# A change to a kernel

A Trainium2 kernel in raw Bass. Each change is traced through the code before it is run; then its result is given, and at the end why.

## The inputs

From the reference program:

~~~python
D_MODEL = 2048
BATCH = 1
SEQ = 256
DEPTH = 1
DEC_BATCH = 8
DEC_SEQ = 1
PAST_LEN = 256
PAGE_SIZE = 128
MIX_WIDTH = D_MODEL
ATT_WIDTH = MIX_WIDTH // 2
CONV_WIDTH = MIX_WIDTH - ATT_WIDTH
V_DIM = 128
N_ATT_HEADS = ATT_WIDTH // V_DIM
QK_HALF = V_DIM // 2
QK_DIM = 2 * QK_HALF
CONV_K = 3
N_GROUPS = 4
EXPERTS_PER_GROUP = 8
N_EXPERTS = N_GROUPS * EXPERTS_PER_GROUP
TOP_K = 2
D_EXPERT = D_MODEL // 4
MOE_BLOCK = 128
Q_BLOCK = 128
EPS = 1e-6
IN_COLS = 3 * ATT_WIDTH + 3 * CONV_WIDTH
kernel_name = "hybrid_diffattn_shortconv_hiermoe_step"
_drawn_inputs = setup_inputs
def setup_inputs(seed: int = 0) -> dict:
    key = jax.random.key(seed)
    ks = jax.random.split(key, 26)
    f32 = jnp.float32
    def nrm(k, shape, scale):
        return jax.random.normal(k, shape, f32) * scale
    n_pages = PAST_LEN // PAGE_SIZE
    n_used = DEC_BATCH * n_pages
    n_pool = n_used + max(1, n_used // 4)
    page_table = jax.random.permutation(ks[5], n_pool)[:n_used].reshape(DEC_BATCH, n_pages).astype(jnp.int32)
    return {
        "x_prompt": nrm(ks[0], (BATCH, SEQ, D_MODEL), 1.0),
        "x_sample": nrm(ks[1], (DEC_BATCH, DEC_SEQ, D_MODEL), 1.0),
        "cache_k": nrm(ks[2], (DEPTH, n_pool, PAGE_SIZE, N_ATT_HEADS, QK_DIM), 1.0),
        "cache_v": nrm(ks[3], (DEPTH, n_pool, PAGE_SIZE, N_ATT_HEADS, V_DIM), 1.0),
        "state_conv": nrm(ks[4], (DEPTH, DEC_BATCH, CONV_K - 1, CONV_WIDTH), 1.0),
        "page_table": page_table,
        "norm_mix": 1.0 + nrm(ks[6], (DEPTH, D_MODEL), 0.02),
        "w_in": nrm(ks[7], (DEPTH, D_MODEL, IN_COLS), D_MODEL ** -0.5),
        "g_q": 1.0 + nrm(ks[8], (DEPTH, QK_HALF), 0.02),
        "g_k": 1.0 + nrm(ks[9], (DEPTH, QK_HALF), 0.02),
        "lam_q1": nrm(ks[10], (DEPTH, QK_HALF), 0.1),
        "lam_k1": nrm(ks[11], (DEPTH, QK_HALF), 0.1),
        "lam_q2": nrm(ks[12], (DEPTH, QK_HALF), 0.1),
        "lam_k2": nrm(ks[13], (DEPTH, QK_HALF), 0.1),
        "g_sub": 1.0 + nrm(ks[14], (DEPTH, V_DIM), 0.02),
        "conv_w": nrm(ks[15], (DEPTH, CONV_K, CONV_WIDTH), CONV_K ** -0.5),
        "w_out": nrm(ks[16], (DEPTH, MIX_WIDTH, D_MODEL), MIX_WIDTH ** -0.5),
        "norm_ffn": 1.0 + nrm(ks[17], (DEPTH, D_MODEL), 0.02),
        "w_router_group": nrm(ks[18], (DEPTH, D_MODEL, N_GROUPS), D_MODEL ** -0.5),
        "b_router_group": nrm(ks[19], (DEPTH, N_GROUPS), 0.01),
        "w_router_expert": nrm(ks[20], (DEPTH, D_MODEL, N_EXPERTS), D_MODEL ** -0.5),
        "b_router_expert": nrm(ks[21], (DEPTH, N_EXPERTS), 0.01),
        "w_gate": nrm(ks[22], (DEPTH, N_EXPERTS, D_MODEL, D_EXPERT), D_MODEL ** -0.5),
        "w_up": nrm(ks[23], (DEPTH, N_EXPERTS, D_MODEL, D_EXPERT), D_MODEL ** -0.5),
        "w_down": nrm(ks[24], (DEPTH, N_EXPERTS, D_EXPERT, D_MODEL), D_EXPERT ** -0.5),
    }
def setup_inputs(seed=0):
    import zlib
    import numpy as np
    out = dict(_drawn_inputs(seed))
    spreads = {}
    factors = {'g_q': 3.228,
     'lam_q1': 5.193,
     'g_sub': 8.403,
     'b_router_group': 4.504,
     'b_router_expert': 26.83,
     'norm_ffn': 4.018}
    for name, (base, spread) in spreads.items():
        noise = np.random.default_rng([zlib.crc32(name.encode()), seed]).standard_normal(out[name].shape)
        drawn = base * np.exp(spread * noise) if base else spread * noise
        out[name] = __import__('jax').numpy.asarray(drawn.astype(out[name].dtype))
    for name, factor in factors.items():
        out[name] = (out[name] * factor).astype(out[name].dtype)
    return out
~~~

## The kernel

This version passes the check below. Parts that the changes do not touch are left out, as marked.

~~~python
from contextlib import ExitStack
import concourse.bass as bass
from concourse import mybir
F32 = mybir.dt.float32
I32 = mybir.dt.int32
ALU = mybir.AluOpType
ACT = mybir.ActivationFunctionType
AX = mybir.AxisListType
P = 128
D = 2048
KT = D // P
SEQ = 256
NB = 8
T = SEQ + NB
TT = 3
H = 8
HD = 128
HALF = HD // 2
ATT = H * HD
CONV = D - ATT
CT = CONV // P
# ... lines 22 to 25 left out
EPG = 8
NE = GROUPS * EPG
F = D // 4
FC = F // P
# ... lines 30 to 32 left out
SLOTS = 8
UNIT = 4096
UC = UNIT // KT
TPU = UC // P
EG = 4
C = P // EG
NG = NE // EG
# ... lines 40 to 43 left out
RG = 8
# ... lines 45 to 47 left out
FRONT = ([("q", u) for u in range(4)] + [("k", u) for u in range(4)] + [("v", u) for u in range(4)]
# ... lines 49 to 55 left out
TILES = ([("q", h) for h in range(H)] + [("k", h) for h in range(H)] + [("v", h) for h in range(H)]
         + [(c, i) for i in range(CT) for c in "CXB"] + [("W", j) for j in range(KT)])
TILE_AT = {t: n for n, t in enumerate(TILES)}
BCX = 3 * H
# ... lines 60 to 62 left out
NIN = BCX + 3 * CT
HEAD0 = 2 * H + 2
SAMPLE0 = HEAD0 + 3 * H
PPU = 4
# ... lines 67 to 74 left out
LOADS = [("g", 0), ("u", 0), ("g", 1), ("u", 1), ("d", 0), ("g", 2), ("u", 2), ("d", 1), ("g", 3), ("u", 3), ("d", 2), ("d", 3)]
# ... lines 76 to 100 left out
MIX_BANKS = {(t, j): (2,) if t == 2 else (4, 5, 6, 7) for t, j in STEPS}
# ... lines 102 to 109 left out
Y_BANKS = (4, 1, 2, 0)
NY = 12
AHEAD_W = 2
HT = T // 2
KH = KT // 2
Y_TILES = [2 * i + x for i in range(KT // 2) for x in (1, 0)]
PRODUCTS = ("P1", "P2", "P5", "P6", "P3", "P7", "P4")
PRODUCT = {p: n + 1 for n, p in enumerate(PRODUCTS)}
# ... lines 118 to 126 stand in the diff
        self.eng, self.sem, self.n, self.base = eng, sem, 0, 0
    def add(self, ins):
        ins.then_inc(self.sem, 1)
        self.n += 1
    def wait(self):
        self.eng.wait_ge(self.sem, self.base + self.n)
    def do(self, ins):
        self.add(ins)
        self.wait()
def build(nc, ins, outs):
    ctx = ExitStack()
    with ctx:
        def sb(name, shape, dt=F32):
            return ctx.enter_context(nc.sbuf_tensor(name, shape, dt))
        def sem(name):
            return ctx.enter_context(nc.semaphore(name))
        ring = sb("ring", [P, SLOTS, UNIT])
        xa = sb("xa", [P, TT, D])
        bc = sb("bc", [P, 2 * KT * T])
        cat = sb("cat", [P, KT, T])
# ... lines 147 to 153 left out
        psum = ctx.enter_context(nc.psum_tensor("bank", [P, 8, 512], F32))
        bank = [psum[:, i, :] for i in range(8)]
# ... lines 156 to 167 left out
        lo, hi = slice(0, HT), slice(HT, T)
        heads, convs = slice(0, KH), slice(KH, KT)
# ... lines 170 to 172 left out
        hT = bc[:, 0:KT * T].rearrange("p (k t) -> p k t", t=T)
        qkT = bc[:, KT * T:].rearrange("p (k t) -> p k t", t=T)
        vrow = xa[:, 0, :].rearrange("p (t c) -> p t c", t=2)
        qrows = xa[0:NB, 0, 0:ATT]
        tmp = xa[:, 1:3, :].rearrange("p a n -> p (a n)")
# ... lines 178 to 180 left out
        sq = [tmp[:, 1296 + T * i:1296 + T * i + T] for i in range(2)]
        diff = tmp[:, 1824:2208]
        diffT = tmp[:, 2208:2592]
        rstd = [tmp[:, 1824 + T * i:1824 + T * i + T] for i in range(2)]
# ... lines 185 to 212 left out
        gqk = piece(2)
# ... lines 214 to 219 left out
        lamraw = ring[:, SLOTS - 1, 256:256 + 4 * HALF]
        lamprod = ring[:, SLOTS - 1, 512:512 + HALF]
        sqjunk = ring[:, SLOTS - 2, 0:D]
        spread = ring[:, SLOTS - 2, D:D + TT * P].rearrange("p (t c) -> p t c", t=TT)
        rstdB = ring[:, SLOTS - 3, D:D + T]
        sqjunk2 = ring[:, SLOTS - 3, 0:P]
        token_sums = ring[:, SLOTS - 3, P:P + NB]
        cold = ring[:, SLOTS - 3, 2 * P:3 * P]
# ... lines 228 to 233 stand in the diff
        s2 = xa[:, 2, 0:KH * HT].rearrange("p (k t) -> p k t", t=HT)
        s4 = xa[:, 2, KH * HT:(2 * KH - 1) * HT].rearrange("p (k t) -> p k t", t=HT)
        s4_last = bc[:, y0 + 3 * T + KH * HT:y0 + 3 * T + (KH + 1) * HT]
        S1, S2 = [s1[:, k] for k in range(KH)], [s2[:, k] for k in range(KH)]
        S4 = [s4[:, k] for k in range(KH - 1)] + [s4_last]
# ... lines 239 to 318 left out
        xT_stored = sem("xT_stored")
# ... lines 320 to 322 left out
        h_ready = sem("h_ready")
        tile_done = sem("tile_done")
        squared = sem("squared")
        summed = sem("summed")
        rooted = sem("rooted")
        qk_ready = sem("qk_ready")
# ... lines 329 to 357 left out
        s_probs = sem("s_probs")
        s_pair = sem("s_pair")
# ... lines 360 to 365 stand in the diff
        y_squared = sem("y_squared")
        sq_added = sem("sq_added")
# ... lines 368 to 431 left out
        front_at = {}
        for n, unit in enumerate(FRONT):
            front_total[slot_of(n)] += 16 * (PPU if unit[0] in ("KP", "VP") else 1)
            front_at[unit] = (slot_of(n), front_total[slot_of(n)])
        def arrived(eng, unit):
            s, value = front_at[unit]
            eng.wait_ge(slot_full[s], value)
        def quarters(u):
            w = ring[:, front_at[("W", u)][0], :].rearrange("p (k c) -> p k c", k=KT)
# ... lines 441 to 446 stand in the diff
        def used_wait(eng, n):
            kind, u = FRONT[n]
            if n + SLOTS < NFRONT and FRONT[n + SLOTS] == ("W", KT // 2 - AHEAD_W):
                eng.wait_ge(product_done, NPROD)
            elif n + SLOTS < NFRONT and FRONT[n + SLOTS] == ("W", KT // 2 - 1):
                eng.wait_ge(product_done, NPROD * 2)
# ... lines 453 to 458 stand in the diff
                eng.wait_ge(page_mul, 8 * (u + 1))
# ... lines 460 to 466 stand in the diff
            w_in = ins["w_in"].rearrange("l (k p) n -> (l p) k n", p=P)
            w_out = ins["w_out"].rearrange("l (k p) n -> (l p) k n", p=P)
# ... lines 469 to 471 left out
            for n, (kind, u) in enumerate(FRONT):
                s = slot_of(n)
                if n == 0:
                    w0 = w_in[:, :, COLUMN[kind]:COLUMN[kind] + UC]
                    to = ring[:, s, :].rearrange("p (k c) -> p k c", k=KT)
                    sp.dma_start(to[:, 0:KT // 2, :], w0[:, 0:KT // 2, :]).then_inc(w0_half, 16)
                    sp.dma_start(to[:, KT // 2:, :], w0[:, KT // 2:, :]).then_inc(slot_full[s], 16)
                    sp.dma_start(consts[:, NFIRST:], ins["consts"][:, NFIRST:]).then_inc(consts2_in, 16)
                    continue
                if n == SLOTS - 3:
                    sp.dma_start(pages[:, :], ins["page_table"].rearrange("(o b) g -> o (b g)", o=1)).then_inc(pages_in, 16)
                    sp.wait_ge(h_ready, KT)
# ... lines 484 to 510 left out
            def source(g, m):
                kind, j = LOADS[m // 2]
                src = {"g": wg, "u": wu, "d": wd}[kind][bass.ds(g, 1), :, j, (m % 2) * UNIT:(m % 2 + 1) * UNIT]
# ... lines 514 to 523 left out
            def pairs(g, it):
                for n in range(UPG // 2):
                    kind, j = LOADS[n]
# ... lines 527 to 531 left out
                    src = {"g": wg, "u": wu, "d": wd}[kind][bass.ds(g, 1), :, j, :].rearrange("o p n -> p (o n)")
# ... lines 533 to 569 left out
            with sp.Else():
                for n in range(SLOTS):
                    kind, j = LOADS[n]
# ... lines 573 to 577 left out
                    src = {"g": wg, "u": wu, "d": wd}[kind][NG - 1, :, j, :]
                    sp.dma_start(ring[:, s:s + 2, :].rearrange("p a n -> p (a n)"), src).then_inc(slot_full[s], 16)
                    sp.sem_inc(slot_full[s + 1], 16)
                for m in range(2 * SLOTS, UPG - 1):
# ... lines 582 to 587 left out
                    src = wd[NG - 1, :, EG - 1, :].rearrange("p (c d) -> p c d", c=FC)
                    to = ring[:, s:s + 2, :].rearrange("p a (c d) -> p (a c) d", c=FC // 2)
# ... lines 590 to 614 left out
        def _(pe):
# ... lines 616 to 641 left out
            pe.matmul(bank[4][:, P:2 * P], const("ones"), spread[:, 1, :], start=True, stop=True).then_inc(factors, 1)
            def bank_free(n):
# ... lines 644 to 654 stand in the diff
                    pe.wait_ge(w0_half, 16)
                else:
                    arrived(pe, unit)
                bank_free(n)
                w = ring[:, front_at[unit][0], :].rearrange("p (k c) -> p k c", k=KT)
                for k in range(KT):
                    if n == 0:
# ... lines 662 to 667 stand in the diff
            def half_sums(t):
                pe.wait_ge(squared, t + 1)
                if t == 0:
                    pe.wait_ge(consts2_in, 16)
                if t >= 1:
                    pe.wait_ge(rooted, t)
                pe.matmul(bank[3][:, 0:T], const("blk"), sq[t % 2], start=True, stop=True).then_inc(summed, 1)
# ... lines 675 to 681 stand in the diff
                    pe.wait_ge(rows_out, t)
                if t >= H:
                    for i in range(2):
                        pe.transpose(bank[4][:, i * P:i * P + P], src[:, i * P:i * P + P], ident)
                pe.transpose(bank[4][0:NB, 2 * P:3 * P], src[:, SEQ:T], ident).then_inc(rows_T, 1)
            def head_sums(h):
                pe.wait_ge(o_squared, h + 1)
                if h >= 1:
# ... lines 690 to 696 stand in the diff
                    for c in range(2):
                        half = slice(c * HALF, (c + 1) * HALF)
                        m = pe.matmul(bank[5 + c][:, b0:b0 + q1], qkT[half, h, q0:q1], qkT[half, H + h, 0:q1],
# ... lines 700 to 749 left out
                                  pick[:, h, 0:2, :], start=True, stop=True)
                m.then_inc(s_picked, 1)
# ... lines 752 to 762 stand in the diff
                    head_sums(h - 1)
                if 0 <= h < H:
# ... lines 765 to 777 left out
            def router_products(n):
# ... lines 779 to 784 left out
                pe.matmul(bank[6][c * C:(c + 1) * C, 0:T], wrv[:, j, :], yT[:, j, :], start=n < EG, stop=n >= KT - EG,
                          skip_group_check=True).then_inc(router, 1)
            turned = [0]
            def y_turn(at):
                t, g = at
                n = P if t < 2 else NB
                to = bank[Y_BANKS[turned[0] % 4]]
# ... lines 792 to 799 left out
            def product(i, name, rows, weights, to, start, end):
                for k in range(KH):
                    m = pe.matmul(bank[to][:, 0:HT], weights[:, k, :], rows[k], start=start and k == 0, stop=end and k == KH - 1,
                                  skip_group_check=True)
                m.then_inc(product_done, 1)
            def two_tiles(i):
                w = quarters(i)
                base = NPROD * i
                first = i == 0
# ... lines 809 to 875 left out
            for at in Y_ORDER:
# ... lines 877 to 881 left out
                pe.matmul(bank[3][:, 0:4 * NE], late("tri"), both4, start=True, stop=False,
                          skip_group_check=True)
                pe.wait_ge(assigned, 2)
                pe.matmul(bank[3][:, NE:(TT + 1) * NE], const("ones"), before_.rearrange("p t e -> p (t e)"), start=False, stop=True,
                          skip_group_check=True).then_inc(ranked, 1)
# ... lines 887 to 906 left out
            def first_rows(half):
                for t in range(TT):
# ... lines 909 to 911 left out
                    for c in range(4):
# ... lines 913 to 917 left out
                        m = pe.matmul(bank[(4, 6)[half]][c * C:(c + 1) * C, 0:256], lhs, rhs, start=t == 0, stop=t == TT - 1,
                                      skip_group_check=True)
# ... lines 920 to 928 left out
            def experts(it, first):
                def weights(kind, j, i):
# ... lines 931 to 1008 left out
                def end_residual(g):
                    for t in (0, 1):
                        cols = slice(1024 + g * PIECE, 1024 + (g + 1) * PIECE)
                        pe.matmul(end_bank(1, g)[:, t * PIECE:(t + 1) * PIECE], ident, xa[:, t, cols], start=t == 0, stop=False,
                                  skip_group_check=True)
# ... lines 1014 to 1134 left out
        def _(act):
# ... lines 1136 to 1151 left out
            A(sqjunk4, xa[:, 1, D // 2:], ACT.Square, accum_out=ssum[:, 3:4]).then_inc(sums1, 1)
            act.wait_ge(x_in[2], 16)
            A(sqjunk2, xs16, ACT.Square, accum_out=ssum[:, 2:3]).then_inc(sums1, 1)
# ... lines 1155 to 1163 left out
            A(cat[:, :, SEQ:T], bank[7][:, 2 * P:3 * P].rearrange("p (b k) -> p k b", k=KT), ACT.Copy).then_inc(raw_copied, 1)
# ... lines 1165 to 1171 left out
            def vec(dst, src):
                act.dma_start(dst, src).then_inc(vecs_in, 16)
# ... lines 1174 to 1185 left out
            act.dma_start(xT_dram, cat[:, :, :]).then_inc(xT_stored, 16)
            act.wait_ge(act_step, 1)
# ... lines 1188 to 1197 stand in the diff
                    act.wait_ge(qk_ready, t - 1)
# ... lines 1199 to 1205 stand in the diff
                A(vTs[:, h * NB:(h + 1) * NB], bank[t % 3][:, SEQ:T], ACT.Copy).then_inc(v_copied, 1)
            def rows_outgoing(t):
                stage, s = kvstage[t % 2], stored[t % 2]
                cols = slice((t % H) * HD, (t % H + 1) * HD)
                act.wait_ge(rows_T, t + 1)
                if t < H:
                    A(qrows[:, cols], bank[4][0:NB, 2 * P:3 * P], ACT.Copy).then_inc(rows_out, 1)
                    if t == H - 1:
                        act.wait_ge(rows_out, H)
                        act.dma_start(qrows_dram, qrows).then_inc(q_stored, 16)
                    return
                if t == H:
                    act.wait_ge(xT_stored, 16)
                if t >= H + 2:
                    act.wait_ge(s, n_stored[t % 2])
                if t == 2 * H:
                    act.wait_ge(q_stored, 16)
                if t >= 2 * H:
                    A(vrow[:, :, cols], bank[4][:, 0:2 * P].rearrange("p (t c) -> p t c", t=2), ACT.Copy).then_inc(v_rows, 1)
                else:
                    A(stage[:, 0:2 * P], bank[4][:, 0:2 * P], ACT.Copy)
                A(stage[0:NB, 2 * P:3 * P], bank[4][0:NB, 2 * P:3 * P], ACT.Copy).then_inc(rows_out, 1)
                act.wait_ge(rows_out, t + 1)
                name = "k" if t < 2 * H else "v"
                src = stage[:, 0:2 * P].rearrange("p (t c) -> p t c", t=2) if t < 2 * H else vrow[:, :, cols]
                if t >= 2 * H:
                    act.wait_ge(v_rows, t - 2 * H + 1)
                act.dma_start(outs[name + "_prompt"].rearrange("l o (t p) h d -> p (l o t) (h d)", p=P)[:, :, cols],
                              src).then_inc(s, 16)
                act.dma_start(outs[name + "_sample"].rearrange("l b o h d -> (l b o) (h d)")[:, cols],
                              stage[0:NB, 2 * P:3 * P]).then_inc(s, 16)
                n_stored[t % 2] += 32
            def head_root(h, cols=SEQ):
                act.wait_ge(o_summed, h + 1)
# ... lines 1240 to 1259 stand in the diff
                    head_root(h - 1)
                if stage == 0 and 0 <= h < H:
# ... lines 1262 to 1268 left out
                if stage == 2 and 0 <= h < H:
                    act.wait_ge(pv, h + 1)
                    A(osq, bank[7][:, 0:SEQ], ACT.Square).then_inc(o_squared, 1)
# ... lines 1272 to 1282 left out
                if n == SAMPLE0 + 3:
                    act.wait_ge(s_whole, 1)
                    A(osq[:, 0:H * NB], osamp[:, 0:H * NB], ACT.Square).then_inc(o_squared, 1)
# ... lines 1286 to 1292 stand in the diff
            act.wait_ge(stash_T, 1)
            A(outrows[0:(2 + NB) * CT, :], bank[5][0:(2 + NB) * CT, 0:P], ACT.Copy).then_inc(stash_out, 1)
# ... lines 1295 to 1302 left out
            for n, j in enumerate(Y_TILES):
# ... lines 1304 to 1306 left out
                A(sqy[n % 2] if n else sacc, yT[:, j, :], ACT.Square).then_inc(y_squared, 1)
# ... lines 1308 to 1314 left out
            for at in Y_ORDER:
# ... lines 1316 to 1320 left out
                to = (h2[:, t, :] if t < 2 else h2s).rearrange("p (c m q) -> p m c q", c=4, m=4)[:, :, :, 32 * g:32 * g + 32]
                A(to, bank[Y_BANKS[n_turned % 4]][0:n, :].rearrange("p (q m c) -> p m c q", m=4, c=4), ACT.Copy).then_inc(h2_ready, 1)
# ... lines 1323 to 1392 left out
        def _(dve):
# ... lines 1394 to 1419 left out
            V.reciprocal(rstdB[:, SEQ:T], rstdB[:, SEQ:T]).then_inc(factors_ready, 1)
# ... lines 1421 to 1423 left out
            for k in range(KT):
                if k % 4 == 0:
                    dve.wait_ge(xT_copied, 1 + k // 4)
                V.scalar_tensor_tensor(hT[:, k, :], cat[:, k, :], gmix[:, k:k + 1], rstdB, ALU.mult, ALU.mult).then_inc(h_ready, 1)
# ... lines 1428 to 1432 left out
            V.tensor_scalar(gqk[:, 0:1], gqk[:, 0:1], HALF ** -0.5, None, ALU.mult).then_inc(act_step, 1)
            st.add(V.tensor_scalar(gsub[:, 1:2], gsub[:, 0:1], 1.0 - LAM_INIT, None, ALU.mult))
            dve.wait_ge(act_step, 2)
            st.do(V.tensor_tensor(lamv[:, 2:3], lamv[:, 0:1], lamv[:, 1:2], ALU.subtract))
# ... lines 1437 to 1439 left out
            st.do(V.tensor_tensor(lamv[:, 0:1], lamv[:, 0:1], const("c0"), ALU.add))
            def normalise(t):
# ... lines 1442 to 1449 stand in the diff
                b, g = divmod(j, NPG)
                dve.wait_ge(page_mul, j + 1)
                s, _ = front_at[("KP", j // PPU)]
                src = ring[:, s, (j % PPU) * ATT:(j % PPU + 1) * ATT].rearrange("p (h c d) -> p h c d", h=H, c=2)
                V.tensor_reduce(keysc[:, g, :, :, b].rearrange("p c h -> p h c"), src, AX.X, ALU.add).then_inc(page_sum, 1)
            def head_out(h):
                dve.wait_ge(o_rooted, h + 1)
                st.do(V.reciprocal(ord_, ord_))
                V.scalar_tensor_tensor(cat[:, h, 0:SEQ], bank[7][:, 0:SEQ], gsub[:, 1:2], ord_, ALU.mult, ALU.mult
                                       ).then_inc(o_ready, 1)
            def bias_scores(i):
# ... lines 1461 to 1469 left out
                st.wait()
# ... lines 1471 to 1473 left out
            def difference(i):
# ... lines 1475 to 1477 left out
                st.do(V.reciprocal(rsum, esum))
# ... lines 1479 to 1482 left out
                st.add(V.scalar_tensor_tensor(diff[:, 0:256], prob[:, 256:512], rsum[:, 1:2], diff[:, 0:256], ALU.mult, ALU.add))
                V.scalar_tensor_tensor(diff[:, 256:384], prob[:, 640:768], rsum[:, 3:4], diff[:, 256:384], ALU.mult, ALU.add
# ... lines 1485 to 1491 stand in the diff
                tap = [convwT[:, j * CT + i:j * CT + i + 1] for j in range(3)]
# ... lines 1493 to 1496 left out
                st.do(V.scalar_tensor_tensor(conv, upad[:, 2:T + 2], tap[2], conv, ALU.mult, ALU.add))
# ... lines 1498 to 1504 stand in the diff
                V.tensor_tensor(cat[:, CT + i, :], conv, bank[n % 3][:, 0:T], ALU.mult).then_inc(conv_ready, 1)
            def self_scores():
                st.do(V.memset(selfqk, 0.0))
                for c in range(2):
                    q = slice(c * HALF, (c + 1) * HALF)
                    ins_ = V.tensor_tensor(selfqk[q, c * H * NB:(c + 1) * H * NB].rearrange("p (h b) -> p h b", h=H),
                                           qkT[q, 0:H, SEQ:T], qkT[q, H:2 * H, SEQ:T], ALU.mult)
# ... lines 1512 to 1539 left out
            def sample_whole():
                dve.wait_ge(s_picked, 1)
                st.wait()
                V.tensor_tensor(osamp[:, 0:H * NB], selfsel, bank[3][:, 0:H * NB], ALU.add).then_inc(s_whole, 1)
            def sum_weights(u, name):
                if u >= KT // 2:
                    return
                w, base = quarters(u), len(SUMS) * u
                if name == "T1":
                    arrived(dve, ("W", u))
                    if u < AHEAD_W:
                        dve.wait_ge(s_pv, NB // 2)
                    else:
                        dve.wait_ge(product_done, NPROD * (u - AHEAD_W + 1))
                else:
# ... lines 1555 to 1563 stand in the diff
                    dve.wait_ge(qk_ready, 2 * H)
                    self_scores()
# ... lines 1566 to 1591 left out
            st.wait()
# ... lines 1593 to 1599 left out
            def add_squares(n):
                dve.wait_ge(y_squared, n + 1)
                if n >= 2:
                    dve.wait_ge(sq_added, n - 1)
# ... lines 1604 to 1610 stand in the diff
            sum_rows(s2, s1, cat[:, heads, lo], ALU.subtract)
            dve.wait_ge(row_sums, 2)
            sum_rows(s4, cat[:, KH:KT - 1, lo], s2[:, 0:KH - 1], ALU.subtract)
            sum_rows(s4_last, cat[:, KT - 1, lo], s2[:, KH - 1], ALU.subtract)
            sum_rows(cat[:, heads, hi], cat[:, heads, lo], cat[:, heads, hi], ALU.subtract)
            def add_product(i, name, to, src):
                base = NPROD * i
                dve.wait_ge(product_done, base + PRODUCT[name])
                earlier = {"P2": "P1", "P3": "P6", "P7": "P5", "P4": "P7"}.get(name)
                if earlier:
                    dve.wait_ge(product_added, base + PRODUCT[earlier])
                V.tensor_tensor(to, to, src, ALU.add).then_inc(product_added, 1)
            for i in range(KT // 2):
# ... lines 1624 to 1626 left out
                even, odd = 2 * i, 2 * i + 1
# ... lines 1628 to 1748 left out
            with dve.Fori(0, npass) as r:
                with dve.Fori(0, NG) as g:
# ... lines 1751 to 1764 left out
                    def mix_adds(step):
                        t, j = step
                        to = MIX_BANKS[step]
                        dve.wait_ge(mixed, it * NSTEPS + (NSTEPS + STEP_AT[step] + 1))
                        if t == 2:
                            V.tensor_tensor(xa[:, 2, 0:512], xa[:, 2, 0:512], bank[to[0]][:, :], ALU.add).then_inc(mix_added, 1)
                            return
                        for n in range(4):
                            part = pieces(xa[:, t, :], n)
                            V.tensor_tensor(part, part, halves(bank[to[n]]), ALU.add).then_inc(mix_added, 1)
# ... lines 1775 to 1806 left out
        def _(pool):
            G = nc.gpsimd
# ... lines 1809 to 1814 stand in the diff
                    arrived(pool, ("KP", j // PPU))
                if b % 4 == 0 and j % NPG == 0:
                    arrived(pool, ("QB", b // 4))
                s, _ = front_at[("KP", j // PPU)]
                sq_, _ = front_at[("QB", b // 4)]
                kp = ring[:, s, (j % PPU) * ATT:(j % PPU + 1) * ATT]
                G.tensor_tensor(kp, kp, ring[:, sq_, (b % 4) * ATT:(b % 4 + 1) * ATT], ALU.mult).then_inc(page_mul, 1)
# ... lines 1822 to 1829 left out
            G.memset(rbias, FAR).then_inc(wr_zero, 1)
# ... lines 1831 to 1833 left out
            G.tensor_tensor(wrv[:, :, GROUPS:].rearrange("p k (g i) -> p k g i", i=last_of), by_group[:, :, :, 0:last_of],
                            by_group[:, :, :, last_of:].to_broadcast([P, KT, GROUPS, last_of]), ALU.subtract).then_inc(wr_step, 1)
            G.tensor_copy(wrv[:, :, 0:GROUPS], wrg).then_inc(wr_step, 1)
            pool.wait_ge(wr_step, 2)
            G.tensor_tensor(wrv, wrv, gffnT.unsqueeze(2).to_broadcast([P, KT, RW]), ALU.mult).then_inc(wr_ready, 1)
            to = rbias[:, RG:].rearrange("p (g i) -> p g i", i=EPG)
# ... lines 1840 to 1842 left out
            G.memset(to[:, :, last_of:], 0.0).then_inc(bias_ready, 1)
            pool.wait_ge(product_done, ALL_PRODUCTS)
            G.memset(xa[:, 2, 0:512], 0.0).then_inc(x2_zero, 1)
# ... lines 1846 to 1899 left out
~~~

## The check

Each version is built for the chip and then run in the instruction-level simulator with its race detector on. The run must end, and the outputs must be finite and agree with the reference within bounds. A version can fail by a data race, a semaphore race, a deadlock, NaN or inf, wrong values, a read of memory that it has not written, or a refusal by the build. The simulator fills memory that was never written with NaN and refuses most reads of bytes that still belong to an earlier tile. The race detector takes semaphore waits and drains, with what follows from them, as order. Queue order serves between TensorE's matmuls and transposes, except in the row-tile case below; on another engine it does not order a compute instruction's write after an earlier compute instruction's read, whatever the distance. It also counts as data races, when nothing orders them, two engines on one PSUM bank and 32-partition quadrant, reads included; two matmuls from different row tiles of one tiling mode into one bank and quadrant; and two Pool instructions in which different Q7 cores both read or both write the same 16 partitions, the cores being counted from each operand's start partition. A wait on an engine's compute instruction covers its earlier compute instructions. Most reads of SBUF or PSUM bytes last written under another tensor's name are refused, padding included.

## Change 1, to the kernel above

~~~diff
--- before.py
+++ after.py
@@ -118,9 +118,17 @@
 SUMS = ("T1", "T3", "T2", "T4")
 SUM = {p: n + 1 for n, p in enumerate(SUMS)}
 NPROD = len(PRODUCTS)
+PLAIN = 4
+QK_ADDED = {"P1": 1, "P2": 2, "P5": 3, "P6": 4, "P3": 5, "P7": 7, "P4": 8}
+NADDED = 8
+QK_TILES = [*range(PLAIN)] + [2 * i + x for i in range(PLAIN // 2, H) for x in (1, 0)]
+QK_PAIRS = H - PLAIN // 2
 ALL_PRODUCTS = NPROD * (KT // 2)
 Y_A, Y_C, Y_B = ((NIN + x) % 3 for x in range(3))
+Q_A, Q_C, Q_B = ((2 * H + x) % 3 for x in range(3))
 X0_BANKS = (3, 4, 5, 6)
+def tiles_done(n):
+    return n + 1 if n < PLAIN else n + 1 - (2 * H - PLAIN)
 X1_BANKS = (0, 1, 2, 3)
 class Steps:
     def __init__(self, eng, sem):
@@ -228,6 +236,14 @@
         xs16 = xa[:, 2, 0:P]
         sqjunk3 = ring[:, SLOTS - 3, D + 512:D + 512 + D // 2]
         sqjunk4 = ring[:, SLOTS - 2, D + 512:D + 512 + D // 2]
+        hs1 = cat[:, 0:4, :].rearrange("p k t -> p (k t)").rearrange("p (k t) -> p k t", t=HT)
+        hs2 = cat[:, 4:8, :].rearrange("p k t -> p (k t)").rearrange("p (k t) -> p k t", t=HT)
+        hs4 = cat[:, 8:11, :].rearrange("p k t -> p (k t)").rearrange("p (k t) -> p k t", t=HT)
+        hs3 = tmp[:, 0:KH * HT].rearrange("p (k t) -> p k t", t=HT)
+        hs4_last = [tmp[:, KH * HT:(KH + 1) * HT], tmp[:, 2352:2352 + HT]]
+        H11, H12, H22 = [hT[:, k, lo] for k in range(KH)], [hT[:, k, lo] for k in range(KH, KT)], [hT[:, k, hi] for k in range(KH, KT)]
+        HS1, HS2, HS3 = ([x[:, k] for k in range(KH)] for x in (hs1, hs2, hs3))
+        HS4 = [hs4[:, k] for k in range(KH - 2)] + hs4_last
         yT = hT
         y0 = KT * T
         s1 = bc[:, y0 + 3 * T:y0 + 3 * T + KH * HT].rearrange("p (k t) -> p k t", t=HT)
@@ -360,6 +376,11 @@
         s_pair_copied = sem("s_pair_copied")
         s_pv = sem("s_pv")
         row_sums = sem("row_sums")
+        h_sums = sem("h_sums")
+        qk_sums_dve = sem("qk_sums_dve")
+        qk_sums_pool = sem("qk_sums_pool")
+        qk_product = sem("qk_product")
+        qk_added = sem("qk_added")
         weight_sums = sem("weight_sums")
         product_done = sem("product_done")
         product_added = sem("product_added")
@@ -441,6 +462,15 @@
             to = ring[:, front_at[("W", (u - AHEAD_W) % (KT // 2))][0], :].rearrange("p (x k c) -> p x k c", x=4, c=P)
             return {"B11": w[:, 0:KH, 0:P], "B12": w[:, 0:KH, P:], "B21": w[:, KH:, 0:P], "B22": w[:, KH:, P:],
                     "T1": to[:, 0], "T2": to[:, 1], "T4": to[:, 2], "T3": w[:, 0:KH, P:]}
+        def qk_unit(i):
+            return FRONT[i]
+        def qk_quarters(i):
+            w = ring[:, front_at[qk_unit(i)][0], :].rearrange("p (k c) -> p k c", k=KT)
+            to = ring[:, front_at[qk_unit(i - 2)][0], :].rearrange("p (x k c) -> p x k c", x=4, c=P)
+            return {"B11": w[:, 0:KH, 0:P], "B12": w[:, 0:KH, P:], "B21": w[:, KH:, 0:P], "B22": w[:, KH:, P:],
+                    "T1": to[:, 0], "T2": to[:, 1], "T4": to[:, 2], "T3": w[:, 0:KH, P:]}
+        def qk_value(i, name):
+            return NADDED * (i - PLAIN // 2) + QK_ADDED[name]
         def y_wait(eng, n):
             i, x = divmod(n, 2)
             eng.wait_ge(product_added, NPROD * i + PRODUCT[("P7", "P4")[x]])
@@ -453,6 +483,9 @@
             elif kind == "W":
                 last = u + AHEAD_W if u + AHEAD_W < KT // 2 else u
                 eng.wait_ge(product_done, NPROD * (last + 1))
+            elif kind in ("q", "k"):
+                last = n + 2 if n + 2 < H else n
+                eng.wait_ge(qk_product, NPROD * (last - PLAIN // 2 + 1))
             elif kind == "KP":
                 eng.wait_ge(page_sum, PPU * (u + 1))
             elif kind == "QB":
@@ -460,7 +493,7 @@
             elif kind == "VP":
                 eng.wait_ge(s_pv, u + 1)
             else:
-                eng.wait_ge(tile_done, TILE_AT[(kind, TPU * u + TPU - 1)] + 1)
+                eng.wait_ge(tile_done, tiles_done(TILE_AT[(kind, TPU * u + TPU - 1)]))
         block = ctx.enter_context(nc.Block())
         @block.sync
         def _(sp):
@@ -644,11 +677,14 @@
                 if n < 3:
                     pe.wait_ge(xT_copied, 1 + n)
                     return
+                if 2 * H <= n < 2 * H + 3:
+                    pe.wait_ge(qk_added, qk_value(H - 1, ("P7", "P4", "P3")[n - 2 * H]))
+                    return
                 kind, i = TILES[n - 3]
                 s, value = {"q": (qk_ready, i + 1), "k": (qk_ready, H + i + 1), "v": (v_copied, i + 1),
                             "C": (c_copied, i + 1), "X": (u_ready, i + 1), "B": (conv_ready, i + 1)}[kind]
                 pe.wait_ge(s, value)
-            def tile(n):
+            def tile(n, between=None):
                 kind, i = TILES[n]
                 unit = (kind, i // TPU)
                 if n == 0:
@@ -662,6 +698,8 @@
                         pe.wait_ge(h_ready, k + 1)
                     if n == 0 and k == KT // 2:
                         arrived(pe, unit)
+                    if between and k == KT // 2:
+                        between()
                     m = pe.matmul(bank[n % 3][:, 0:T], w[:, k, (i % TPU) * P:(i % TPU + 1) * P], hT[:, k, :],
                                   start=k == 0, stop=k == KT - 1)
                 m.then_inc(tile_done, 1)
@@ -675,7 +713,7 @@
             def rows(t):
                 src = qkT[:, t, :] if t < 2 * H else vT[t % 2]
                 if t < 2 * H:
-                    pe.wait_ge(qk_ready, t + 1)
+                    pe.wait_ge(qk_ready, QK_TILES.index(t) + 1)
                 else:
                     pe.wait_ge(v_copied, t - 2 * H + 1)
                 if t >= 1:
@@ -690,7 +728,7 @@
                     pe.wait_ge(o_rooted, h)
                 pe.matmul(bank[3][:, 0:SEQ], const("ones"), osq, start=True, stop=True).then_inc(o_summed, 1)
             def head_scores(h):
-                pe.wait_ge(qk_ready, H + h + 1)
+                pe.wait_ge(qk_ready, H + (h | 1) + 1)
                 if h >= 1:
                     pe.wait_ge(biased, h)
                 for q0, q1, b0 in ((P, SEQ, 0), (0, P, SEQ)):
@@ -752,11 +790,61 @@
             def sample_sums():
                 pe.wait_ge(o_squared, H + 1)
                 pe.matmul(bank[4][:, 0:H * NB], const("ones"), osq[:, 0:H * NB], start=True, stop=True).then_inc(o_summed, 1)
-            for n in range(NIN):
+            def qk_one(name, i, xs, weights, to, start, end):
+                for k in range(KH):
+                    m = pe.matmul(bank[to][:, 0:HT], weights[:, k, :], xs[k], start=start and k == 0, stop=end and k == KH - 1,
+                                  skip_group_check=True)
+                m.then_inc(qk_product, 1)
+            def qk_pair(i):
+                w = qk_quarters(i)
+                first = i == PLAIN // 2
+                sums = 2 * (i - PLAIN // 2)
+                arrived(pe, qk_unit(i))
+                if first:
+                    pe.wait_ge(qk_ready, 2)
+                else:
+                    pe.wait_ge(qk_added, qk_value(i - 1, "P7"))
+                qk_one("P1", i, H11, w["B11"], Q_A, True, False)
+                if first:
+                    half_sums(2 * i - 1)
+                    pe.wait_ge(qk_ready, 3)
+                else:
+                    half_sums(2 * i - 2)
+                    pe.wait_ge(qk_added, qk_value(i - 1, "P4"))
+                qk_one("P2", i, H12, w["B21"], Q_C, True, True)
+                if first:
+                    pe.wait_ge(h_sums, 6)
+                    pe.wait_ge(qk_ready, 4)
+                else:
+                    half_sums(2 * i - 1)
+                    pe.wait_ge(qk_added, qk_value(i - 1, "P3"))
+                pe.wait_ge(qk_sums_dve, sums + 1)
+                qk_one("P5", i, HS1, w["T1"], Q_B, True, False)
+                pe.wait_ge(qk_added, qk_value(i, "P1"))
+                pe.wait_ge(qk_sums_dve, sums + 2)
+                qk_one("P6", i, HS2, w["T2"], Q_A, False, False)
+                pe.wait_ge(qk_added, qk_value(i, "P5"))
+                qk_one("P3", i, HS4, w["B22"], Q_B, False, True)
+                rows(2 * i - 2)
+                pe.wait_ge(qk_added, qk_value(i, "P6"))
+                pe.wait_ge(qk_sums_pool, sums + 1)
+                qk_one("P7", i, HS3, w["T3"], Q_A, False, True)
+                rows(2 * i - 1)
+                pe.wait_ge(qk_added, qk_value(i, "P2"))
+                pe.wait_ge(qk_sums_pool, sums + 2)
+                qk_one("P4", i, H22, w["T4"], Q_C, True, True)
+            for n in range(PLAIN):
                 tile(n)
-                if 1 <= n <= 2 * H:
+                if n >= 1:
                     half_sums(n - 1)
-                if 2 <= n < 3 * H + 2:
+                if n >= 2:
+                    rows(n - 2)
+            for i in range(PLAIN // 2, H):
+                qk_pair(i)
+            half_sums(2 * H - 2)
+            for n in range(2 * H, NIN):
+                tile(n, (lambda: half_sums(2 * H - 1)) if n == 2 * H else None)
+                if n < 3 * H + 2:
                     rows(n - 2)
                 h, stage = divmod(n - HEAD0, 3)
                 if stage == 0 and 1 <= h <= H:
@@ -1188,10 +1276,13 @@
             A(lamv[:, 0:2], lamv[:, 0:2], ACT.Exp).then_inc(act_step, 1)
             n_stored = [0, 0]
             def square(t):
-                act.wait_ge(tile_done, t + 1)
+                if t < PLAIN:
+                    act.wait_ge(tile_done, tiles_done(t))
+                else:
+                    act.wait_ge(qk_added, qk_value(t // 2, ("P7", "P4")[t % 2]))
                 if t >= 2:
                     act.wait_ge(summed, t - 1)
-                A(sq[t % 2], bank[t % 3][:, 0:T], ACT.Square).then_inc(squared, 1)
+                A(sq[t % 2], bank[t % 3][:, 0:T] if t < PLAIN else qkT[:, QK_TILES[t], :], ACT.Square).then_inc(squared, 1)
             def root(t):
                 act.wait_ge(summed, t + 1)
                 if t >= 2:
@@ -1199,7 +1290,7 @@
                 A(rstd[t % 2], bank[3][:, 0:T], ACT.Sqrt, bias=const("eps")).then_inc(rooted, 1)
             def copy_v(h):
                 t = 2 * H + h
-                act.wait_ge(tile_done, t + 1)
+                act.wait_ge(tile_done, tiles_done(t))
                 if h >= 2:
                     act.wait_ge(rows_T, t - 1)
                 A(vT[t % 2], bank[t % 3][:, 0:T], ACT.Copy)
@@ -1240,20 +1331,32 @@
                 if h >= 1:
                     act.wait_ge(o_ready, h)
                 A(ord_[:, 0:cols], bank[3 if h < H else 4][:, 0:cols], ACT.Sqrt, bias=const("eps"), scale=1.0 / HD).then_inc(o_rooted, 1)
-            for n in range(NIN):
-                if n < 2 * H:
-                    square(n)
-                elif n < 3 * H:
+            for n in range(PLAIN):
+                square(n)
+                if n >= 1:
+                    root(n - 1)
+                if n >= 2:
+                    rows_outgoing(n - 2)
+            for i in range(PLAIN // 2, H):
+                if i > PLAIN // 2:
+                    root(2 * i - 2)
+                root(2 * i - 1)
+                rows_outgoing(2 * i - 2)
+                rows_outgoing(2 * i - 1)
+                square(2 * i)
+                square(2 * i + 1)
+            root(2 * H - 2)
+            root(2 * H - 1)
+            for n in range(2 * H, NIN):
+                if n < 3 * H:
                     copy_v(n - 2 * H)
                 elif (n - BCX) % 3 == 0:
                     i = (n - BCX) // 3
-                    act.wait_ge(tile_done, n + 1)
+                    act.wait_ge(tile_done, tiles_done(n))
                     if i >= 1:
                         act.wait_ge(u_ready, i)
                     A(ctmp, bank[n % 3][:, 0:T], ACT.Copy).then_inc(c_copied, 1)
-                if 1 <= n <= 2 * H:
-                    root(n - 1)
-                if 2 <= n < 3 * H + 2:
+                if n < 3 * H + 2:
                     rows_outgoing(n - 2)
                 h, stage = divmod(n - HEAD0, 3)
                 if stage == 0 and 1 <= h <= H:
@@ -1286,7 +1389,7 @@
                 if n == SAMPLE0 + 4:
                     head_root(H, H * NB)
             assert tuple(n_stored) == STORED
-            act.wait_ge(tile_done, NIN)
+            act.wait_ge(tile_done, tiles_done(NIN - 1))
             act.wait_ge(xT_stored, 16)
             for part, ks in enumerate((slice(0, 2), slice(2, KT))):
                 act.dma_start(yT[:, ks, :], xT_dram[:, ks, :]).then_inc(xT_in[part], 16)
@@ -1442,8 +1545,53 @@
                 r = rstd[t % 2]
                 dve.wait_ge(rooted, t + 1)
                 st.do(V.reciprocal(r, r))
-                V.scalar_tensor_tensor(qkT[:, t, :], bank[t % 3][:, 0:T], gqk[:, t // H:t // H + 1], r,
+                n = QK_TILES[t]
+                V.scalar_tensor_tensor(qkT[:, n, :], bank[t % 3][:, 0:T] if t < PLAIN else qkT[:, n, :], gqk[:, n // H:n // H + 1], r,
                                        ALU.mult, ALU.mult).then_inc(qk_ready, 1)
+            def sum_h(to, x, y, op):
+                V.tensor_tensor(to, x, y, op).then_inc(h_sums, 1)
+            def qk_weights(i, name):
+                if i >= H:
+                    return
+                w, base = qk_quarters(i), 2 * (i - PLAIN // 2)
+                if name == "T1":
+                    arrived(dve, qk_unit(i))
+                    if i >= 4:
+                        dve.wait_ge(qk_product, NPROD * (i - 3))
+                    V.tensor_tensor(w["T1"], w["B12"], w["B11"], ALU.subtract).then_inc(qk_sums_dve, 1)
+                else:
+                    dve.wait_ge(qk_sums_dve, base + 1)
+                    V.tensor_tensor(w["T2"], w["B22"], w["T1"], ALU.subtract).then_inc(qk_sums_dve, 1)
+            def qk_add(i, name, earlier, to, src):
+                dve.wait_ge(qk_product, NPROD * (i - PLAIN // 2) + PRODUCT[name])
+                if earlier:
+                    dve.wait_ge(qk_added, NADDED * (i - PLAIN // 2) + earlier)
+                    V.tensor_tensor(to, to, src, ALU.add).then_inc(qk_added, 1)
+                else:
+                    V.tensor_copy(to, src).then_inc(qk_added, 1)
+            def qk_pair(i):
+                a, b, c = (bank[x][:, 0:HT] for x in (Q_A, Q_B, Q_C))
+                even, odd = qkT[:, 2 * i, :], qkT[:, 2 * i + 1, :]
+                qk_add(i, "P1", 0, even[:, lo], a)
+                normalise(2 * i - (1 if i == PLAIN // 2 else 2))
+                qk_add(i, "P2", 1, even[:, lo], c)
+                if i > PLAIN // 2:
+                    r = rstd[(2 * i - 1) % 2]
+                    dve.wait_ge(rooted, 2 * i)
+                    st.add(V.reciprocal(r, r))
+                qk_add(i, "P5", 0, odd[:, hi], b)
+                if i > PLAIN // 2:
+                    st.wait()
+                    n = QK_TILES[2 * i - 1]
+                    V.scalar_tensor_tensor(qkT[:, n, :], qkT[:, n, :], gqk[:, n // H:n // H + 1], r, ALU.mult, ALU.mult
+                                           ).then_inc(qk_ready, 1)
+                qk_add(i, "P6", 0, odd[:, lo], a)
+                qk_weights(i + 1, "T1")
+                qk_add(i, "P3", 4, odd[:, lo], b)
+                qk_weights(i + 1, "T2")
+                qk_add(i, "P7", 3, odd[:, hi], a)
+                qk_add(i, "P7", 0, even[:, hi], a)
+                qk_add(i, "P4", 7, even[:, hi], c)
             prev = prevT.rearrange("p (b j i) -> p b j i", b=NB, j=2)
             out = stash.rearrange("p (r i) -> p r i", i=CT)
             def page(j):
@@ -1485,7 +1633,7 @@
                                        ).then_inc(diffed, 1)
             def conv_input(i):
                 n = BCX + 3 * i + 1
-                dve.wait_ge(tile_done, n + 1)
+                dve.wait_ge(tile_done, tiles_done(n))
                 dve.wait_ge(c_copied, i + 1)
                 V.tensor_tensor(upad[:, 2:T + 2], ctmp, bank[n % 3][:, 0:T], ALU.mult).then_inc(u_ready, 1)
                 dve.wait_ge(u_ready, i + 1)
@@ -1498,7 +1646,7 @@
                 st.add(V.tensor_copy(out[:, :, i], upad[:, SEQ:T + 2]))
             def conv_output(i):
                 n = BCX + 3 * i + 2
-                dve.wait_ge(tile_done, n + 1)
+                dve.wait_ge(tile_done, tiles_done(n))
                 if i == 3:
                     for x in range(2):
                         dve.wait_ge(stored[x], STORED[x])
@@ -1555,9 +1703,31 @@
                     dve.wait_ge(weight_sums, base + SUM["T2" if name == "T4" else "T1"])
                 x, y = {"T1": ("B12", "B11"), "T3": ("B22", "B12"), "T2": ("B22", "T1"), "T4": ("B21", "T2")}[name]
                 V.tensor_tensor(w[name], w[x], w[y], ALU.subtract).then_inc(weight_sums, 1)
-            for n in range(NIN):
-                if 1 <= n <= 2 * H:
+            for n in range(PLAIN):
+                if n >= 1:
                     normalise(n - 1)
+                if n == 1:
+                    dve.wait_ge(h_ready, KT)
+                    dve.wait_ge(xT_stored, 16)
+                    sum_h(hs1, hT[:, heads, hi], hT[:, convs, hi], ALU.add)
+                    dve.wait_ge(h_sums, 1)
+                    sum_h(hs2, hs1, hT[:, heads, lo], ALU.subtract)
+                if n == 2:
+                    dve.wait_ge(h_sums, 2)
+                    sum_h(hs4, hT[:, KH:KT - 2, lo], hs2[:, 0:KH - 2], ALU.subtract)
+                    for x in range(2):
+                        sum_h(hs4_last[x], hT[:, KT - 2 + x, lo], hs2[:, KH - 2 + x], ALU.subtract)
+                    sum_h(hs3, hT[:, heads, lo], hT[:, heads, hi], ALU.subtract)
+                if n == 3:
+                    dve.wait_ge(tile_done, tiles_done(1))
+                    qk_weights(PLAIN // 2, "T1")
+                    qk_weights(PLAIN // 2, "T2")
+            for i in range(PLAIN // 2, H):
+                qk_pair(i)
+            for n in range(2 * H, NIN):
+                if n == 2 * H:
+                    normalise(2 * H - 2)
+                    normalise(2 * H - 1)
                 if n == 2 * H + 1:
                     st.add(V.memset(upad[:, 0:2], 0.0))
                     dve.wait_ge(raw_copied, 2)
@@ -1604,7 +1774,7 @@
                 V.tensor_tensor(sacc, sacc, sqy[n % 2], ALU.add).then_inc(sq_added, 1)
             def sum_rows(to, x, y, op):
                 V.tensor_tensor(to, x, y, op).then_inc(row_sums, 1)
-            dve.wait_ge(tile_done, NIN)
+            dve.wait_ge(tile_done, tiles_done(NIN - 1))
             dve.wait_ge(o_ready, H + 1)
             sum_rows(s1, cat[:, heads, hi], cat[:, convs, hi], ALU.add)
             dve.wait_ge(row_sums, 1)
@@ -1809,6 +1979,13 @@
             G.memset(nmax[:, 0:1], 0.0).then_inc(zeroed, 1)
             G.memset(cold, 0.0).then_inc(cold_zero, 1)
             pool.wait_ge(h_ready, 1)
+            for i in range(PLAIN // 2, H):
+                w, base = qk_quarters(i), 2 * (i - PLAIN // 2)
+                arrived(pool, qk_unit(i))
+                pool.wait_ge(qk_sums_dve, base + 1)
+                G.tensor_tensor(w["T3"], w["B22"], w["B12"], ALU.subtract).then_inc(qk_sums_pool, 1)
+                pool.wait_ge(qk_sums_dve, base + 2)
+                G.tensor_tensor(w["T4"], w["B21"], w["T2"], ALU.subtract).then_inc(qk_sums_pool, 1)
             def multiply_page(j):
                 b = j // NPG
                 if j % PPU == 0:
~~~

### Trace

1. The hunks in order.
   - Constants: `PLAIN = 4`, `QK_ADDED`, `QK_TILES`, banks Q_A, Q_C, Q_B and `tiles_done`.
   - Views hs1, hs2, hs4 in `cat`; hs3 and hs4_last in `tmp`.
   - Five semaphores; `qk_quarters`; the `used_wait` branch for q and k.
   - PE: `bank_free`, `tile(between)`, `rows`, `head_scores` and `qk_pair`.
   - ACT: `square` and the loop order, with `tiles_done` waits.
   - DVE: `normalise`, row sums, weight sums, adds and the loop.
   - Pool: T3 and T4.

2. Constants. 2H = 16 gives Q_A = 1, Q_C = 2, Q_B = 0. QK_TILES is 0,1,2,3,5,4,7,6,...,15,14. `tiles_done(3)` = 4 and `tiles_done(16)` = 5, so the count stays dense: PE increments `tile_done` only for tiles 0–3 and 16 up.

3. Algebra. The views are A11 = H11, A12 = H12, A22 = H22. hs1 = A21+A22, hs2 = hs1−A11, hs3 = A11−A21, hs4 = A12−hs2. Weights: T1 = B12−B11, T2 = B22−T1, T3 = B22−B12, T4 = B21−T2.
   - even lo = P1+P2.
   - Bank 1 holds P1, then P1+P6, then P1+P6+P7. Bank 0 holds P5, then P5+P3.
   - odd lo = P1+P6+P5+P3; odd hi = P5+(P1+P6+P7); even hi = P1+P6+P7+P4.
   
   These are the Winograd outputs, T4 carrying the opposite sign that makes P4 an addition. The signs and halves agree.

4. Sizes. KH·HT = 8·132 = 1056 = 4·264, so hs1 and hs2 fill four `cat` tiles each; hs4 has 6·132 = 792 = 3·264. The two leftovers are `tmp[1056:1188]` and `tmp[2352:2484]`. sq ends at 1824 and rstd at 1824+528 = 2352, so neither touches them.

5. Is `cat` still needed as xT? DVE waits `h_ready` KT and `xT_stored` 16 before hs1. That covers its own reads and the DMA read. hs2 waits `h_sums` 1, hs4 waits 2. Six increments follow in all, and PE waits `h_sums` 6 before P5, the first use. Later writes to `cat`, `diff` and vT come after the last pair's products. kvstage is written from t = 8, while hs3 is live; its address is in left-out lines, so no finding can rest on it.

6. First pair, i = 2. Bank 1 held tile 1: P1 waits `qk_ready` 2. Bank 2 held tile 2: P2 waits 3. Bank 0 held tile 3: P5 waits 4. Could `qk_ready` 4 never come? DVE does P1's copy, then `normalise(3)`, which needs rooted 4. ACT's `root(3)` needs summed 4, from `half_sums(3)` right after P1. No cycle.

7. Banks within a pair. P6 waits P1 added (1); P3 waits P5 added (3); P7 waits P6 added (4); P4 waits P2 added (2). Next pair: P1 waits 7, after both reads of P7; P2 waits 8; P5 waits 5. Each bank is thus read before PE writes it again. P6 and P7 use start False after P1 set the bits in bank 1, and P3 after P5 in bank 0. No other start touches those banks meanwhile, as `half_sums` uses bank 3 and `rows` bank 4. By the Trainium skill's PSUM page DVE reads leave the bits alone, so the sums accumulate.

8. DVE read-after-write. P2 waits 1, P3 waits 4, P7 waits 3, P4 waits 7, each offset by 8(i−2). The copy of P7 into even hi is the seventh increment, matching `QK_ADDED["P7"] = 7`. The reciprocal for position 2i−1 is added to `st` and `st.wait()` precedes its use.

9. Middle pair, i = 3. `square(4)` waits value 7 and reads tile 5, complete at 6. `square(5)` waits 8 and reads tile 4. `half_sums(4)` follows P1, `half_sums(5)` follows P2. ACT runs `root(4)`, `root(5)`. DVE normalises position 4 after rooted 5 and position 5 after rooted 6; through ACT this also orders its own earlier writes. `rows(4)` waits index 5+1 = 6, and DVE reaches that before P6's copy, without needing `rows`. `rows_outgoing(4)` and `(5)` follow, then `square(6)`. `root(5)` waits `qk_ready` 4, already met.

10. Last pair and handover. ACT squares 14 and 15; PE issues `half_sums(14)` and, inside tile 16, `half_sums(15)` after rooted 15. `square(15)` needs summed 14, met in pair 7. `root(15)` needs `qk_ready` 14, which pair 7 reaches. Tiles 16, 17, 18 use banks 1, 2, 0 and wait P7, P4, P3 of pair 7, matching. Tile 19 waits v_copied 1. `rows` ran to 13 and continues at n−2 = 14.

11. Weight slots. Pair 2 puts its T sums in slot 0 after tile_done 2. Pair 3 uses slot 1 after P6 of pair 2, later in PE order than tile 3. Pair 4 uses slot 2 after `qk_product` 7. Pair 7 uses slot 5 after 28, which is pairs 2–5. T3 overwrites B12 only after T1 has read it (`qk_sums_dve` base+1); T4 waits base+2. PE waits the pool count before P7 and P4, and no product reads B12.

12. Reload. n = 0 waits product 7, n = 2 waits 21, n = 5 waits 42, n = 6 waits 35, n = 7 waits 42. These cover both own B use and T use, and through P4 the DVE and Pool reads. All eight q and k units load without these waits, so SP cannot block the phase. Could a second fill meet `arrived` early? It starts only after the products that depend on those waits.

13. Heads. The k tile of even head h sits at position H+h+1, so `H + (h | 1) + 1` covers it; an odd head is covered too. Pool work is elementwise on equal partitions in SBUF, legal there. Pool now issues the pages after its sums for pair 7; the printed pair phase needs no page result.

14. The riskiest new accesses are the in-place `normalise` on `qkT` and the reuse of `cat` for row sums. The first closes by `rooted`, the second by `dve.wait_ge(xT_stored, 16)`. What is left is placement in unseen lines, kvstage above all, and slight rounding growth. The forecast is a pass.

Verdict before the run: it passes the check (chance of passing: 83 in 100).

### Result

The version passed the check.

## Why change 1 passed

A near version deadlocked:

~~~text
DeadlockException: Deadlock detected!
simulate(): machine quiescent with 9 timeline(s) still parked — deadlock:
  Core 0: DVE waits for ACT, ACT waits for DVE.
  The program has branches, so an instruction said to be still to come may never run.
  Core 0: DVE is stuck at I-5043 (Reciprocal, kernel.py:1535): rooted (Sem144) is 3 and must be >= 4. ACT I-4315 (Activation, kernel.py:1290) would add 1, but comes 3 instructions after I-4311, where ACT is stuck; 12 more instructions would add to it.
[cut]
~~~

From that version to this one:

~~~diff
--- before.py
+++ after.py
@@ -1332,8 +1332,22 @@
                     act.wait_ge(o_ready, h)
                 A(ord_[:, 0:cols], bank[3 if h < H else 4][:, 0:cols], ACT.Sqrt, bias=const("eps"), scale=1.0 / HD).then_inc(o_rooted, 1)
-            for n in range(NIN):
-                if n < 2 * H:
-                    square(n)
-                elif n < 3 * H:
+            for n in range(PLAIN):
+                square(n)
+                if n >= 1:
+                    root(n - 1)
+                if n >= 2:
+                    rows_outgoing(n - 2)
+            for i in range(PLAIN // 2, H):
+                if i > PLAIN // 2:
+                    root(2 * i - 2)
+                root(2 * i - 1)
+                rows_outgoing(2 * i - 2)
+                rows_outgoing(2 * i - 1)
+                square(2 * i)
+                square(2 * i + 1)
+            root(2 * H - 2)
+            root(2 * H - 1)
+            for n in range(2 * H, NIN):
+                if n < 3 * H:
                     copy_v(n - 2 * H)
                 elif (n - BCX) % 3 == 0:
@@ -1343,7 +1357,5 @@
                         act.wait_ge(u_ready, i)
                     A(ctmp, bank[n % 3][:, 0:T], ACT.Copy).then_inc(c_copied, 1)
-                if 1 <= n <= 2 * H:
-                    root(n - 1)
-                if 2 <= n < 3 * H + 2:
+                if n < 3 * H + 2:
                     rows_outgoing(n - 2)
                 h, stage = divmod(n - HEAD0, 3)
~~~

The place most easily broken is the ACT order where plain tiles give way to products. `square(4)` now waits `qk_added` 7, the copy that ends P7 of pair 2. DVE reaches that copy only after `normalise(3)`, which sits right after P1's copy and waits `rooted` 4. That increment is `root(3)`.

In the passing loop the first trip of the pair loop runs `root(2 * i - 1)`, which is `root(3)`, then `rows_outgoing(2)` and `rows_outgoing(3)`, and only then `square(2 * i)`. `root(3)` needs `summed` 4, which PE gives in `half_sums(3)` straight after P1, so it waits on nothing later in the pair.

The near version kept one loop: `square(n)` first, `root(n - 1)` after. At n = 4 ACT stops in `square(4)` before `root(3)`. The message shows this: DVE stuck at a Reciprocal with `rooted` 3 and 4 needed, the missing increment 3 instructions past ACT's stuck point, and 12 more after it, which are `root(4)` to `root(15)`. I-4311 is likely `square(4)`'s wait, since its text is cut.

The rule comes from the code and the message: each engine runs its own stream in order, so a wait for a partner's result, placed ahead of the increment its partner needs before it can give that result, closes a cycle.

On a chip. No chip run of this version is shown, and a pass in the simulator leaves that open.

The trace in hindsight. The forecast was right. Step 6 came nearest: it asked whether `qk_ready` 4 could fail to come and traced `normalise(3)` to `rooted` 4 and to `half_sums(3)`. It closed with "No cycle" without placing `root(3)` ahead of `square(4)` on ACT, the very order that the near version lacked. Step 9 lists the ACT order for the next pair only, and step 14 names other risks. Step 5 left kvstage's address open and step 14 leaned on it as unseen placement; the pass settles that the simulator found no conflict there, and that the rounding growth stayed within bounds.

To carry over. When a loop's source changes from one tile at a time to pairs finished later, follow each engine's stream over the changeover and check that it issues the increment its partner needs before it waits for that partner's pair result.
